# A change to a kernel

A Trainium2 kernel in raw Bass. Each change is traced through the code before it is run; then its result is given, and at the end why.

## The inputs

From the reference program:

~~~python
D_MODEL = 1024
BATCH = 1
SEQ = 512
DEPTH = 1
HG_HEADS = 4
HG_KDIM = 128
HG_VDIM = 128
HG_WIDTH = HG_HEADS * HG_VDIM
HG_FDIM = HG_HEADS * HG_KDIM
HG_CHUNK = 64
ATT_HEADS = 4
ATT_HEAD_DIM = 128
ATT_WIDTH = ATT_HEADS * ATT_HEAD_DIM
IDX_HEADS = 8
IDX_DIM = 64
INDEX_TOPK_MAX = 256
QUERY_BLOCK = 128
D_MIX = HG_WIDTH + ATT_WIDTH
ROPE_THETA = 500000.0
ROPE_FRACTION = 4
D_FF = -(-8 * D_MODEL // (3 * 256)) * 256
N_MOD = 6
EPS = 1e-6
IN_SIZES = (HG_FDIM, HG_FDIM, HG_WIDTH, HG_WIDTH,
            ATT_WIDTH, ATT_WIDTH, ATT_WIDTH,
            IDX_HEADS * IDX_DIM, IDX_DIM, IDX_HEADS)
D_IN = sum(IN_SIZES)
kernel_name = "hymba_hgrn2_dsa_block"
_drawn_inputs = setup_inputs
def setup_inputs(seed: int = 0) -> dict:
    key = jax.random.key(seed)
    ks = jax.random.split(key, 20)
    nrm = lambda k, shape, s: jax.random.normal(k, shape, jnp.float32) * s
    gain = lambda k, shape: 1.0 + 0.02 * jax.random.normal(k, shape, jnp.float32)
    x = nrm(ks[0], (BATCH, SEQ, D_MODEL), 1.0)
    c = nrm(ks[1], (BATCH, D_MODEL), 1.0)
    positions = (jnp.arange(SEQ, dtype=jnp.int32)[None, :]
                 + jax.random.randint(ks[2], (BATCH, 1), 0, 4096, dtype=jnp.int32))
    return {
        "x": x,
        "c": c,
        "positions": positions,
        "w_ada": nrm(ks[3], (DEPTH, D_MODEL, N_MOD * D_MODEL), 0.5 * D_MODEL ** -0.5),
        "b_ada": nrm(ks[4], (DEPTH, N_MOD * D_MODEL), 0.01),
        "norm_pre_mix": gain(ks[5], (DEPTH, D_MODEL)),
        "norm_post_mix": gain(ks[6], (DEPTH, D_MODEL)),
        "norm_pre_ffn": gain(ks[7], (DEPTH, D_MODEL)),
        "norm_post_ffn": gain(ks[8], (DEPTH, D_MODEL)),
        "w_in": nrm(ks[9], (DEPTH, D_MODEL, D_IN), D_MODEL ** -0.5),
        "hgrn_lower_bound": nrm(ks[10], (DEPTH + 1, HG_FDIM), 1.0),
        "hgrn_out_norm": gain(ks[11], (DEPTH, HG_WIDTH)),
        "idx_k_norm_w": gain(ks[12], (DEPTH, IDX_DIM)),
        "idx_k_norm_b": nrm(ks[13], (DEPTH, IDX_DIM), 0.02),
        "w_out": nrm(ks[14], (DEPTH, D_MIX, D_MODEL), D_MIX ** -0.5),
        "w_ffn_in": nrm(ks[15], (DEPTH, D_MODEL, 2 * D_FF), D_MODEL ** -0.5),
        "w_ffn_out": nrm(ks[16], (DEPTH, D_FF, D_MODEL), D_FF ** -0.5),
    }
def setup_inputs(seed=0):
    import zlib
    import numpy as np
    out = dict(_drawn_inputs(seed))
    spreads = {}
    factors = {'b_ada': 3.092,
     'norm_pre_mix': 4.832,
     'norm_post_mix': 8.0,
     'norm_pre_ffn': 22.583,
     'norm_post_ffn': 35.699,
     'hgrn_out_norm': 8.0,
     'idx_k_norm_w': 8.0,
     'idx_k_norm_b': 8.0}
    for name, (base, spread) in spreads.items():
        noise = np.random.default_rng([zlib.crc32(name.encode()), seed]).standard_normal(out[name].shape)
        drawn = base * np.exp(spread * noise) if base else spread * noise
        out[name] = __import__('jax').numpy.asarray(drawn.astype(out[name].dtype))
    for name, factor in factors.items():
        out[name] = (out[name] * factor).astype(out[name].dtype)
    return out
~~~

## The kernel

This version passes the check below. Parts that the changes do not touch are left out, as marked.

~~~python
from contextlib import ExitStack
import numpy as np
import concourse.bass as bass
from concourse import mybir
P = 128
D_MODEL = 1024
SEQ = 512
HG_HEADS = 4
ATT_HEADS = 4
HEAD = 128
IDX_HEADS = 8
IDX_DIM = 64
TOPK = min(256, SEQ // 4)
D_FF = -(-8 * D_MODEL // (3 * 256)) * 256
ROPE_THETA = 500000.0
EPS = 1e-6
KT = D_MODEL // P
TT = SEQ // P
FT = D_FF // P
COL_Q, COL_F, COL_I, COL_G = 0, 512, 1024, 1536
COL_AQ, COL_AK, COL_AV, COL_IQ, COL_IK = 2048, 2560, 3072, 3584, 4096
IK_COLS = IDX_DIM + IDX_HEADS
D_IN = COL_IK + IK_COLS
G_IDX, G_HG, G_ATT, G_OUT, G_FIN, G_FOUT = 0, 5, 21, 33, 41, 85
N_GROUPS = G_FOUT + FT
U_HG, U_ATT, U_OUT, U_FIN, U_FOUT = (1, 1, 1, 2), (5, 5, 5), (9, 9, 9, 6), (11, 11, 11, 8), (22, 22, 22, 19)
ADA_COLS = 512
START_ADA, HG_ADA = KT, 2 * HG_HEADS
LEVELS = 10
ROUNDS = TOPK // 8
NEG = -1e30
TAKEN = -3e38
C_BADA, C_PRE_MIX, C_POST_MIX, C_PRE_FFN, C_POST_FFN, C_ONORM, C_LB = 0, 48, 56, 64, 72, 80, 84
N_PRM = 92
def build(nc, x, c, positions, w_ada, b_ada, norm_pre_mix, norm_post_mix, norm_pre_ffn, norm_post_ffn, w_in,
          hgrn_lower_bound, hgrn_out_norm, idx_k_norm_w, idx_k_norm_b, w_out, w_ffn_in, w_ffn_out, rope_const, out):
    f32, f32r, u32, i32 = mybir.dt.float32, mybir.dt.float32r, mybir.dt.uint32, mybir.dt.int32
    ALU, ACT = mybir.AluOpType, mybir.ActivationFunctionType
    ds = bass.ds
    ctx = ExitStack()
    with ctx:
        def sb(name, cols, dt=f32, parts=P):
            return ctx.enter_context(nc.sbuf_tensor(name, [parts, cols], dt))
        def sem(name):
            return ctx.enter_context(nc.semaphore(name))
# ... lines 46 to 51 left out
        res = sb("res", 5376)
        score = sb("score", 1152)
        bias = sb("bias", 1280)
        rope = sb("rope", 2048)
        adaw = sb("adaw", 4 * ADA_COLS)
        ada_rows = sb("ada_rows", ADA_COLS)
        silu_pad = sb("silu_pad", KT * 32)
        row_sel = sb("row_sel", 4)
        gate_ffn = sb("gate_ffn", D_MODEL)
        masks = sb("masks", 5 * P)
        ident = sb("ident", P)
        ones = sb("ones", P)
        dup = sb("dup", P)
        swap_head = sb("swap_head", 32, parts=32)
        swap_idx = sb("swap_idx", P)
        prm_rows = sb("prm_rows", P)
        c_rows = sb("c_rows", P, parts=KT)
        prm = sb("prm", N_PRM)
        rc = sb("rc", 4)
        knorm = sb("knorm", 2)
# ... lines 72 to 81 left out
        mx, nmx, rs, ri = sb("mx", TT), sb("nmx", TT), sb("rs", TT), sb("ri", TT)
        def part(t, at, n=SEQ):
            return t[:, at:at + n]
        f_, q_sig, q_raw, g_sig, g_raw, q_f, k_b, tot, i_t, i_tok, o_sq, o_rstd, o_n = (
            part(act, n * SEQ) for n in range(13))
        att_hg = act[:, 13 * SEQ:13 * SEQ + 2560]
        at_diag = att_hg.rearrange("p (c x) -> p c x", x=SEQ + P)[:, :, 0:P]
# ... lines 89 to 93 left out
        ang = [part(act, 7168 + SEQ * n) for n in range(4)]
        pos_i = part(act, 9216)
        pos, turn_fix = part(act, 5120), part(act, 5632)
        f_w, g_w = part(act, 9216), part(act, 9728)
        xr = part(res, 0, TT * D_MODEL)
        iq = part(res, 0, 2048)
        ik, ikw, r_tmp = part(res, 2048), part(res, 2560), part(res, 3072)
        relu = [part(res, 3584), part(res, 4096)]
        r_tmp2 = part(res, 4608)
        pt = part(res, 0, 2048)
        aq, ak, av, av_tok = part(res, 2048), part(res, 2560), part(res, 3072), part(res, 3584)
        p_off = [4096, 4224, 4480, 4864]
        probs = [part(res, p_off[t], P * (t + 1)) for t in range(TT)]
        gate_mix = part(score, 0, 1024)
        s_off = [None, 0, 256, 640]
        b_off = [0, 128, 384, 768]
        sc_t = [None] + [part(score, s_off[t], P * (t + 1)) for t in range(1, TT)]
        bias_t = [part(bias, b_off[t], P * (t + 1)) for t in range(TT)]
        cos_h, sin_h, cos_i, sin_i = (part(rope, n * SEQ) for n in range(4))
# ... lines 113 to 115 left out
        ps = [ctx.enter_context(nc.psum_tensor(f"ps{b}", [P, SEQ], f32)) for b in range(8)]
# ... lines 117 to 125 left out
        ada_used, mod_ok, scale_ok = sem("ada_used"), sem("mod_ok"), sem("scale_ok")
# ... lines 127 to 130 left out
        ang_step, sin_ok = sem("ang_step"), sem("sin_ok")
# ... lines 132 to 134 left out
        idx_swap, idx_t, idx_ok = sem("idx_swap"), sem("idx_t"), sem("idx_ok")
        ikm_mm, ikc_ok, iksq_ok, ikv_mm, ikln, ikr_ok = (sem(n) for n in (
            "ikm_mm", "ikc_ok", "iksq_ok", "ikv_mm", "ikln", "ikr_ok"))
        ikn_step, ikn_ok, ikd_mm, ik_ok, wt_mm, wt_ok = (sem(n) for n in (
            "ikn_step", "ikn_ok", "ikd_mm", "ik_ok", "wt_mm", "wt_ok"))
        sc_mm, sc_relu, sc_acc, causal_ok = sem("sc_mm"), sem("sc_relu"), sem("sc_acc"), sem("causal_ok")
        top_max, top_rep, bias_ok = sem("top_max"), sem("top_rep"), sem("bias_ok")
        f_sig, f_ok, hp_ok, q_ok, i_raw, iv_mm, iv_ok, g_ok = (sem(n) for n in (
            "f_sig", "f_ok", "hp_ok", "q_ok", "i_raw", "iv_mm", "iv_ok", "g_ok"))
        outer_out = sem("outer_out")
        lvl_ready, lvl_mm, lvl_out, tot_ok = sem("lvl_ready"), sem("lvl_mm"), sem("lvl_out"), sem("tot_ok")
        o_mm, osq_ok, oss_mm, oln_ok, ors_ok, on_ok, hg_out = (sem(n) for n in (
            "o_mm", "osq_ok", "oss_mm", "oln_ok", "ors_ok", "on_ok", "hg_out"))
        a_raw, a_swap, a_t, a_rope, v_mm, v_ok = (sem(n) for n in ("a_raw", "a_swap", "a_t", "a_rope", "v_mm", "v_ok"))
        lg_mm, lg_ok, nm_ok, exp_ok, ri_ok, p_ok, pt_mm, pt_ok, pv_mm, att_out = (sem(n) for n in (
            "lg_mm", "lg_ok", "nm_ok", "exp_ok", "ri_ok", "p_ok", "pt_mm", "pt_ok", "pv_mm", "att_out"))
        raw_taken, tile_done, yb_ok = sem("raw_taken"), sem("tile_done"), sem("yb_ok")
        gc_ok, diag_ok, gate_mm, gate_ok = sem("gc_ok"), sem("diag_ok"), sem("gate_mm"), sem("gate_ok")
        xs_hi, xs_ok = sem("xs_hi"), sem("xs_ok")
# ... lines 154 to 159 left out
        def idx_slot(n):
            return (n + 3) % 4, (1 if n == 4 else 0)
        @block.sync
        def _(sp):
            def wait_apart(s, value):
                sp.wait_ge(s, value)
                sp.sem_inc(sp_waits, 1)
# ... lines 167 to 176 left out
            for k in range(START_ADA):
                if k >= len(start_slot):
                    sp.wait_ge(ada_used, k - len(start_slot) + 1)
                sp.dma_start(start_slot[k % len(start_slot)],
                             w_ada[0][k * P:(k + 1) * P, 0:4 * ADA_COLS]).then_inc(start_loaded[k], 16)
# ... lines 182 to 185 left out
            def load_cols(src, col, n, slot):
                sp.dma_start(w_raw[slot][:, 0:KT * n].rearrange("p (k n) -> p k n", k=KT),
                             src[0].rearrange("(k p) n -> p k n", p=P)[:, :, ds(col, n)]).then_inc(w_loaded[slot], 16)
            def load_rows(src, k, slot):
                sp.dma_start(w_raw[slot][:, :], src[0][ds(k * P, P), :]).then_inc(w_loaded[slot], 16)
# ... lines 191 to 195 left out
            def load_hg(h, j):
                wait_apart(lo_ok, h * 4 + (j + 2))
                load_cols(w_in, h * P + hg_cols[j], P, j)
            def load_att(h, j):
                wait_apart(lo_ok, h * 3 + (G_ATT - 2 + j))
                load_cols(w_in, h * P + (COL_AQ, COL_AK, COL_AV)[j], P, j)
            def load_out(k):
                sp.wait_ge(lo_ok, G_OUT - 2 + min(k, 2) if k < 4 else G_OUT - 3 + k)
                load_rows(w_out, k, k % 4)
            def ada_half(half, at, n):
                return w_ada[0].rearrange("(k p) n -> p k n", p=P)[:, 4 * half:4 * half + 4, ds(at, n)]
            def load_gates_ada(h, half):
                wait_apart(ada_used, h * 2 + (START_ADA + half))
                slot = adaw[:, :].rearrange("p (k n) -> p k n", k=4)
                for n, col in enumerate((16, 40)):
                    sp.dma_start(slot[:, :, n * 2 * P:(n + 1) * 2 * P],
                                 ada_half(half, h * 2 * P + col * P, 2 * P)).then_inc(ada_loaded, 16)
            def load_norm_ada(h, half):
                if half == 0:
                    sp.wait_ge(ada_used, START_ADA + HG_ADA + (2 * h - 1 if h else 0))
                elif h == 0:
                    sp.wait_ge(o_mm, HG_HEADS)
                else:
                    sp.wait_ge(ada_used, START_ADA + HG_ADA + 2 * h)
                slot, done = ((adaw[:, :], ada_loaded), (ada_late, late_loaded))[half]
                sp.dma_start(slot.rearrange("p (k n) -> p k n", k=4),
                             ada_half(half, (24 + 4 * h) * P, ADA_COLS)).then_inc(done, 16)
# ... lines 223 to 282 left out
        def _(pool):
            steps = [0]
            def step(ins):
                steps[0] += 1
                ins.then_inc(const_step, 1)
                pool.wait_ge(const_step, steps[0])
            step(pool.memset(ones[:, :], 1.0))
            step(pool.memset(eps[:, :], EPS))
            step(pool.affine_select(out=ident[:, :], in_=ones[:, :], compare_op=ALU.is_equal, fill=0.0, base=0,
                                    pattern=[[-1, P]], channel_multiplier=1))
            step(pool.memset(silu_pad[:, :], 0.0))
            step(pool.memset(row_sel[:, :], 0.0))
            step(pool.affine_select(out=row_sel[:, :], in_=row_sel[:, :], compare_op=ALU.not_equal, fill=1.0, base=0,
                                    pattern=[[-32, 4]], channel_multiplier=1))
            for half in range(2):
                step(pool.tensor_copy(dup[0:IDX_DIM, half * IDX_DIM:(half + 1) * IDX_DIM],
                                      ident[0:IDX_DIM, 0:IDX_DIM]))
            step(pool.memset(swap_head[:, :], 0.0))
            for lo in range(2):
                step(pool.affine_select(out=swap_head[:, 16 * lo:16 * lo + 16], in_=swap_head[:, 16 * lo:16 * lo + 16],
                                        compare_op=ALU.not_equal, fill=1.0, base=0 if lo else -16,
                                        pattern=[[-1, 16]], channel_multiplier=1))
            step(pool.memset(swap_idx[:, :], 0.0))
            for lo in range(2):
                v = swap_idx[:, :].rearrange("p (b n) -> p b n", b=2)[:, :, 8 * lo:8 * lo + 8]
                step(pool.affine_select(out=v, in_=v, compare_op=ALU.not_equal, fill=1.0, base=0 if lo else -8,
                                        pattern=[[-IDX_DIM, 2], [-1, 8]], channel_multiplier=1))
            step(pool.memset(bias_t[0], 0.0))
            step(pool.affine_select(out=bias_t[0], in_=bias_t[0], compare_op=ALU.is_ge, fill=NEG, base=0,
                                    pattern=[[-1, P]], channel_multiplier=1))
            pool.memset(top8[:, :], 0.0).then_inc(consts, 1)
            def level_mask(n):
                h, nb = 1 << n, P >> (n + 1)
                m = masks[:, n * P:(n + 1) * P]
                v = m.rearrange("p (b two h) -> p b two h", b=nb, two=2)
                step(pool.memset(m, 1.0))
                step(pool.memset(v[:, :, 0, :], 0.0))
                step(pool.affine_select(out=m, in_=m, compare_op=ALU.is_ge, fill=0.0, base=0,
                                        pattern=[[-2 * h, nb], [0, 2 * h]], channel_multiplier=1))
                step(pool.affine_select(out=m, in_=m, compare_op=ALU.is_ge, fill=0.0, base=h - 1,
                                        pattern=[[2 * h, nb], [0, 2 * h]], channel_multiplier=-1))
            for m in range(5):
                level_mask(m)
            pool.sem_inc(masks_ok, 1)
        @block.scalar
        def _(sc):
            def split_hi(slot, use, free, n=1024):
                sc.wait_ge(w_loaded[slot], use * 16 + 16)
                if free is not None:
                    sc.wait_ge(group_done, free)
                sc.activation(w_hi[slot][:, 0:n], w_raw[slot][:, 0:n], ACT.Copy).then_inc(hi_ok, 1)
            sc.wait_ge(c_mm, 1)
            sc.wait_ge(const_step, 4)
            sc.activation(silu_pad[:, :].rearrange("p (k m) -> p k m", k=KT)[:, :, 0], ps[6][:, 0:KT],
                          ACT.Silu).then_inc(silu_ok, 1)
            def row_stats(seen, t):
                n = TT * seen + t
                if seen:
                    sc.wait_ge(res_ok, 2 * (t + 1))
                    sc.wait_ge(ysq_ok, 2 * min(t + 2, TT))
                else:
                    sc.wait_ge(x_loaded[t], 16)
# ... lines 345 to 353 left out
            def norm_hi(seen, shift_at, scale_cols):
                for k in range(0, KT, 2):
                    n = KT * seen + k
                    sc.wait_ge(xt_mm, n + 2)
                    if k >= 4:
                        sc.wait_ge(hlo_ok, n - 2)
                    sc.activation(h32[(k + 1) % 4], ps[k + 1][:, :], ACT.Identity, scale=scale_cols[:, k + 1:k + 2],
                                  bias=mod[:, shift_at + k + 1:shift_at + k + 2]).then_inc(h32_odd, 1)
                    sc.wait_ge(h32_even, n // 2 + 1)
                    sc.activation(h_hi[:, k * SEQ:(k + 1) * SEQ], h32[k % 4], ACT.Copy).then_inc(hhi_ok, 1)
                    sc.wait_ge(h32_odd, n // 2 + 1)
                    sc.activation(h_hi[:, (k + 1) * SEQ:(k + 2) * SEQ], h32[(k + 1) % 4], ACT.Copy).then_inc(hhi_ok, 1)
            nc.scalar.preload_act_table_set("natural_log_exp_and_others")
            sc.wait_ge(const_step, 2)
            for t in range(TT):
                row_stats(0, t)
            def sines(n):
                sc.wait_ge(ang_step, (12, 14, 25, 27)[n])
                sc.activation((cos_i, sin_i, cos_h, sin_h)[n], ang[(2, 3, 0, 1)[n]], ACT.Sin).then_inc(sin_ok, 1)
            split_hi(3, 0, None)
            split_hi(0, 0, None)
            sc.wait_ge(scale_ok, 1)
            norm_hi(0, 0, scale_mix)
            for n in range(5):
                rows = IK_COLS if n == 4 else P
                sc.wait_ge(group_done, n + 1)
                sc.activation(ikw[0:rows, :] if n == 4 else iq[:, n * SEQ:(n + 1) * SEQ], ps[n % 2][0:rows, :],
                              ACT.Copy).then_inc(acc_free[n % 2], 1)
                if n < 3:
                    slot, use = idx_slot(n + 2)
# ... lines 384 to 397 left out
            def hg_f(hh):
                sc.wait_ge(group_done, hh * 4 + (G_HG + 1))
                if not (isinstance(hh, int) and hh == 0):
                    sc.wait_ge(raw_taken, hh)
                sc.activation(f_, ps[1][:, :], ACT.Sigmoid).then_inc(f_sig, 1)
                split_hi(2, hh + U_HG[2], hh * 4 + 4)
            def hg_q(hh):
                sc.wait_ge(group_done, hh * 4 + (G_HG + 2))
                sc.activation(q_sig, ps[0][:, :], ACT.Sigmoid)
                sc.activation(q_raw, ps[0][:, :], ACT.Copy).then_inc(q_ok, 1)
                split_hi(3, hh + U_HG[3], hh * 4 + 5)
            def hg_i(hh):
                sc.wait_ge(group_done, hh * 4 + (G_HG + 3))
                sc.activation(i_t, ps[1][:, :], ACT.Copy).then_inc(i_raw, 1)
                split_hi(0, hh + (U_HG[0] + 1), hh * 4 + 6)
            def hg_g(hh):
                sc.wait_ge(group_done, hh * 4 + (G_HG + 4))
                sc.activation(g_sig, ps[0][:, :], ACT.Sigmoid)
                sc.activation(g_raw, ps[0][:, :], ACT.Copy).then_inc(g_ok, 1)
                split_hi(1, hh + (U_HG[1] + 1), hh * 4 + 7)
            def level_32(h):
                sc.wait_ge(lvl_mm, h * LEVELS + 7)
                sc.wait_ge(lvl_out, h * 6 + 6)
                pv = ps[2][:, :].rearrange("p (c t) -> p c t", c=TT)
                sc.activation(at_diag[0:32, :, 32:64], pv[0:32, :, 32:64], ACT.Copy)
                sc.activation(at_diag[64:96, :, 96:128], pv[64:96, :, 96:128], ACT.Copy).then_inc(outer_out, 1)
            def level_64(h):
                sc.wait_ge(lvl_mm, h * LEVELS + 8)
                pv = ps[3][:, :].rearrange("p (c t) -> p c t", c=TT)
                sc.activation(at_diag[0:64, :, 64:128], pv[0:64, :, 64:128], ACT.Copy).then_inc(outer_out, 1)
            def outer_levels(h):
                sc.wait_ge(lvl_mm, h * LEVELS + 9)
                sc.activation(att_hg[:, P:2 * P], ps[2][:, 0:P], ACT.Copy)
                sc.activation(att_hg[:, 2 * SEQ + 3 * P:3 * SEQ], ps[2][:, P:2 * P], ACT.Copy).then_inc(outer_out, 1)
                sc.wait_ge(lvl_mm, h * LEVELS + 10)
                sc.activation(att_hg[:, 0:2 * SEQ].rearrange("p (c t) -> p c t", c=2)[:, :, 2 * P:4 * P],
                              ps[3][:, :].rearrange("p (c t) -> p c t", c=2), ACT.Copy).then_inc(outer_out, 1)
            def att_raw(h, js=(0, 1, 2)):
                for j, dst in ((j, (aq, ak, av)[j]) for j in js):
                    sc.wait_ge(group_done, h * 3 + (G_ATT + j + 1))
                    sc.activation(dst, ps[(1, 0, 1)[j]][:, :], ACT.Copy).then_inc(a_raw, 1)
                    if j == 0:
                        split_hi(2, h + U_ATT[2], h * 3 + 21)
                    else:
                        split_hi(j - 1, h + (U_ATT[j - 1] + 1), h * 3 + (G_ATT + j))
            def ada_out(bank, done, before):
                sc.wait_ge(ada_used, done)
                if before is not None:
                    sc.wait_ge(ada_sum, before)
                sc.activation(ada_rows[:, :], ps[bank][:, :], ACT.Copy).then_inc(rows_ok, 1)
            def hg_body(h, last):
                sc.wait_ge(iv_mm, h + 1)
                sc.activation(i_tok, ps[6][:, :], ACT.Copy).then_inc(iv_ok, 1)
                if last:
                    att_raw(0, (0,))
                    ada_out(5, h * 2 + (START_ADA + 2), h)
                    level_32(h)
                    att_raw(0, (1,))
                else:
                    hg_f(h + 1)
                    hg_q(h + 1)
                    ada_out(5, h * 2 + (START_ADA + 2), h)
                    level_32(h)
                    hg_i(h + 1)
                level_64(h)
                outer_levels(h)
                sc.wait_ge(o_mm, h + 1)
                sc.activation(o_sq, ps[7][:, :], ACT.Square).then_inc(osq_ok, 1)
                if last:
                    att_raw(0, (2,))
                else:
                    hg_g(h + 1)
                nc.scalar.preload_act_table_set("natural_log_exp_and_others")
                sc.wait_ge(oss_mm, h + 1)
                sc.activation(o_rstd, ps[4][:, :], ACT.Ln, scale=1.0 / HEAD, bias=eps[:, :]).then_inc(oln_ok, 1)
                sc.wait_ge(oln_ok, h + 1)
                sc.activation(o_rstd, o_rstd, ACT.Exp, scale=-0.5).then_inc(ors_ok, 1)
# ... lines 475 to 481 left out
            sc.wait_ge(ikd_mm, 1)
            sc.activation(ik, ps[6][:, :], ACT.Copy).then_inc(ik_ok, 1)
            hg_i(0)
            hg_g(0)
            n = 0
            for t in range(1, TT):
                for h in range(IDX_HEADS):
                    sc.wait_ge(sc_mm, n + 1)
                    if n >= 2:
                        sc.wait_ge(sc_acc, n - 1)
                    sc.activation(relu[n % 2][:, 0:P * (t + 1)], ps[2 + n % 4][:, 0:P * (t + 1)],
                                  ACT.Relu).then_inc(sc_relu, 1)
                    n += 1
            with sc.Fori(0, HG_HEADS - 1) as h:
                hg_body(h, False)
            hg_body(HG_HEADS - 1, True)
            def split_x_hi(k):
                tile_k = slice(k * SEQ, (k + 1) * SEQ)
                sc.activation(h_hi[:, tile_k], mix[:, tile_k], ACT.Copy).then_inc(xs_hi, 1)
            def att_body(h, last):
                if last:
                    for k in range(4):
                        split_x_hi(k)
                        if k in (1, 2):
                            split_hi(1 + k, U_OUT[1 + k], G_OUT)
                sc.wait_ge(v_mm, h + 1)
                sc.activation(av_tok, ps[6][:, :], ACT.Copy).then_inc(v_ok, 1)
                def put_pt(t):
                    sc.wait_ge(pt_mm, h * 4 + (t + 1))
                    sc.activation(pt.rearrange("p (s t) -> p s t", s=TT)[:, 0:t + 1, t * P:(t + 1) * P],
                                  ps[4 + t % 2][:, 0:P * (t + 1)].rearrange("p (s t) -> p s t", s=t + 1),
                                  ACT.Copy).then_inc(pt_ok, 1)
                for t in range(TT):
                    sc.wait_ge(nm_ok, h * 4 + (t + 1))
# ... lines 516 to 529 left out
            for n in range(4):
                sc.wait_ge(gate_mm, 4 * n + 4)
                dst = (gate_mix if n < 2 else gate_ffn)[:, (n % 2) * SEQ:(n % 2 + 1) * SEQ]
                sc.activation(dst, ps[(2, 3, 4, 6)[n]][:, :], ACT.Copy).then_inc(gate_ok, 1)
            with sc.Fori(1, ATT_HEADS - 1) as h:
                att_body(h, False)
# ... lines 536 to 589 left out
        def _(ve):
            V = nc.vector
            def wait_apart(s, value):
                ve.wait_ge(s, value)
                ve.sem_inc(ve_waits, 1)
            def split_lo(g, slot, n=1024):
                ve.wait_ge(hi_ok, g + 1)
                V.tensor_tensor(w_lo[slot][:, 0:n], w_raw[slot][:, 0:n], w_hi[slot][:, 0:n].bitcast(f32),
                                ALU.subtract).then_inc(lo_ok, 1)
            def split_x_lo(k):
                ve.wait_ge(xs_hi, k + 1)
                part_k = slice(k * SEQ, (k + 1) * SEQ)
                V.tensor_tensor(h_lo[:, part_k], mix[:, part_k], h_hi[:, part_k].bitcast(f32),
                                ALU.subtract).then_inc(xs_ok, 1)
# ... lines 604 to 608 left out
            def astep(ins):
                steps[0] += 1
                ins.then_inc(ang_step, 1)
                ve.wait_ge(ang_step, steps[0])
            def norm_rows(seen, t):
                ve.wait_ge(rstd_ok, TT * seen + t + 1)
                V.tensor_scalar(xn[:, t * D_MODEL:(t + 1) * D_MODEL], xr[:, t * D_MODEL:(t + 1) * D_MODEL],
                                rstd[:, t:t + 1], None, ALU.mult).then_inc(xn_ok, 1)
# ... lines 617 to 634 left out
                def lo(k):
                    ve.wait_ge(hhi_ok, KT * seen + k + 1)
                    V.tensor_tensor(h_lo[:, k * SEQ:(k + 1) * SEQ], h32[k % 4],
                                    h_hi[:, k * SEQ:(k + 1) * SEQ].bitcast(f32), ALU.subtract).then_inc(hlo_ok, 1)
# ... lines 639 to 679 left out
            def rotate(dst, partner, cos, sin, n, t1, t2):
                V.tensor_tensor(t1, dst, cos, ALU.mult)
                V.tensor_tensor(t2, partner, sin, ALU.mult).then_inc(idx_t, 1)
                ve.wait_ge(idx_t, n + 1)
                V.tensor_tensor(dst, t1, t2, ALU.add).then_inc(idx_ok, 1)
# ... lines 685 to 713 left out
            for t in range(1, TT):
                for h in range(IDX_HEADS):
# ... lines 716 to 718 left out
                    if h == 0:
                        V.tensor_scalar(sc_t[t], r, w, None, ALU.mult).then_inc(sc_acc, 1)
                    else:
                        ve.wait_ge(sc_acc, n)
# ... lines 723 to 733 left out
            def head_tail(h):
                V.tensor_copy(hp_out[:, :], hg_par[:, ds(h * 3 + 2, 1)]).then_inc(hp_ok, 1)
                ve.wait_ge(ors_ok, h + 1)
                V.tensor_tensor(o_n, ps[7][:, :], o_rstd, ALU.mult).then_inc(on_ok, 1)
                ve.wait_ge(on_ok, h + 1)
                ve.wait_ge(hp_ok, h * 2 + (2 if isinstance(h, int) and h == HG_HEADS - 1 else 3))
                V.scalar_tensor_tensor(out=mix[:, ds(h * SEQ, SEQ)], in0=o_n, scalar=hp_out[:, :], in1=g_w,
                                       op0=ALU.mult, op1=ALU.mult).then_inc(hg_out, 1)
                ve.wait_ge(hg_out, h + 1)
            def hg_body(h):
                def find_eight(n):
                    t = n % 3 + 1
                    if not (isinstance(h, int) and h == 0 and n < 3):
                        wait_apart(top_rep, h * 12 + (n - 2))
                    V.max(top8[:, 8 * (t - 1):8 * t], sc_t[t]).then_inc(top_max, 1)
                def take_eight(n):
                    t = n % 3 + 1
                    wait_apart(top_max, h * 12 + (n + 1))
                    V.match_replace(out=sc_t[t], in_to_replace=top8[:, 8 * (t - 1):8 * t], in_values=sc_t[t],
                                    imm_value=TAKEN).then_inc(top_rep, 1)
                V.tensor_copy(hp[:, :], hg_par[:, ds(h * 3, 2)]).then_inc(hp_ok, 1)
                ve.wait_ge(f_sig, h + 1)
                ve.wait_ge(hp_ok, 1 if isinstance(h, int) and h == 0 else h * 2)
                V.tensor_scalar(f_w, f_, hp[:, 0:1], hp[:, 1:2], ALU.mult, ALU.add).then_inc(f_ok, 1)
                ve.wait_ge(f_ok, h + 1)
# ... lines 759 to 764 left out
                for st in range(LEVELS):
                    half = 0 if st == 0 else 1 << (st - 1)
                    ve.wait_ge(lvl_mm, h * LEVELS + (st + 1))
                    if st == 0:
                        V.tensor_tensor(q_f, q_f, f_w, ALU.mult).then_inc(lvl_ready, 1)
                    elif st < LEVELS - 1:
                        nb = SEQ // (2 * half)
# ... lines 772 to 777 left out
                                        tv[:, :, 0:1].to_broadcast([P, nb, half]), ALU.mult)
                        V.tensor_tensor(kv[:, :, 0, :], kv[:, :, 0, :],
                                        tv[:, :, 1:2].to_broadcast([P, nb, half]), ALU.mult).then_inc(lvl_ready, 1)
                        nxt = tot[:, t_off:t_off + nb]
                        V.tensor_tensor(nxt, tv[:, :, 0], tv[:, :, 1], ALU.mult).then_inc(tot_ok, 1)
                        src, t_off = nxt, t_off + nb
                    rounds = ((0,), (), (1,), (2, 3), (4,), (5, 6), (7,), (8, 9), (10,), (11,))[st]
                    for n in rounds:
                        find_eight(n)
                    pv = ps[2 + st % 2][:, :].rearrange("p (c t) -> p c t", c=TT)
                    if st == 0:
                        V.tensor_tensor(at_diag, pv, ident[:, None, :].to_broadcast([P, TT, P]),
                                        ALU.mult).then_inc(lvl_out, 1)
                    elif st < 6:
                        m = masks[:, None, (st - 1) * P:st * P].bitcast(u32).to_broadcast([P, TT, P])
                        wait_apart(lvl_out, h * 6 + st)
                        V.copy_predicated(at_diag, m, pv).then_inc(lvl_out, 1)
                    if st == 1:
                        if not (isinstance(h, int) and h == 0):
                            head_tail(h - 1)
                        ve.wait_ge(g_ok, h + 1)
                        V.tensor_tensor(g_w, g_raw, g_sig, ALU.mult).then_inc(raw_taken, 1)
                    if st == 8:
                        ve.wait_ge(ada_sum, h + 1)
                        V.tensor_tensor(mod[:, ds(h * 2 + 16, 2)], ps[5][:, 0:2], prm[:, ds(h * 2 + 16, 2)], ALU.add)
                        V.tensor_tensor(mod[:, ds(h * 2 + 40, 2)], ps[5][:, 2:4], prm[:, ds(h * 2 + 40, 2)],
# ... lines 804 to 816 left out
            def adaln_set(h):
                ve.wait_ge(ada_sum, h + (HG_HEADS + 1))
                V.tensor_tensor(mod[:, ds(h * 4 + 24, 4)], ps[6][:, 0:4], prm[:, ds(h * 4 + 24, 4)],
                                ALU.add).then_inc(mod_ok, 1)
            def att_body(h, first, last):
# ... lines 822 to 839 left out
                def normalise(t):
                    ve.wait_ge(exp_ok, h * 4 + (t + 1))
                    V.reciprocal(ri[:, t:t + 1], rs[:, t:t + 1]).then_inc(ri_ok, 1)
                    ve.wait_ge(ri_ok, h * 4 + (t + 1))
                    V.tensor_scalar(probs[t], probs[t], ri[:, t:t + 1], None, ALU.mult).then_inc(p_ok, 1)
                for t in range(TT):
                    wait_apart(lg_mm, h * 4 + (t + 1))
# ... lines 847 to 911 left out
            def swiglu(i, v):
                ve.wait_ge(silu_done[v], i + 1)
                ve.wait_ge(group_done, i * 4 + (G_FIN + 2 * v + 2))
                V.tensor_tensor(act[:, ds(i * 2 * SEQ + v * SEQ, SEQ)], silu_g[v], ps[2 * v + 1][:, :],
                                ALU.mult).then_inc(act_ok[v], 1)
# ... lines 917 to 921 left out
            def split_act(k, slot):
                at = slice(slot * SEQ, (slot + 1) * SEQ)
                if isinstance(k, int) and k < 4:
                    ve.wait_ge(h_free, k + 1)
                else:
                    ve.wait_ge(group_done, k + (G_FOUT - 3))
                V.tensor_copy(h_hi[:, at], act[:, ds(k * SEQ, SEQ)]).then_inc(xs_hi, 1)
                ve.wait_ge(xs_hi, k + (KT + 1))
                V.tensor_tensor(h_lo[:, at], act[:, ds(k * SEQ, SEQ)], h_hi[:, at].bitcast(f32),
                                ALU.subtract).then_inc(xs_ok, 1)
# ... lines 932 to 956 left out
        def _(te):
            mm = nc.tensor.matmul
            def feature_step(k, slot, bank, rows=P, freeing=False):
                wh = w_hi[slot][:, k * rows:(k + 1) * rows]
                wl = w_lo[slot][:, k * rows:(k + 1) * rows]
                hh, hl = h_hi[:, k * SEQ:(k + 1) * SEQ], h_lo[:, k * SEQ:(k + 1) * SEQ]
                for n, (a, b) in enumerate(((wh, hh), (wh, hl), (wl, hh))):
                    last = mm(ps[bank][0:rows, :], a, b, start=(k == 0 and n == 0), stop=(k == KT - 1 and n == 2))
                if k == KT - 1:
                    last.then_inc(group_done, 1)
                elif freeing:
                    last.then_inc(h_free, 1)
            def feature_group(g, slot, bank, rows=P, h_count=None, freeing=False):
                te.wait_ge(lo_ok, g + 1)
                for k in range(KT):
                    if h_count is not None:
                        te.wait_ge(hlo_ok, h_count + k + 1)
                    feature_step(k, slot, bank, rows, freeing and k < 4)
            def row_tile(slot, x_slot, t, first=False, last_one=False):
                at = x_slot * SEQ + t * P
                xh, xl = h_hi[:, at:at + P], h_lo[:, at:at + P]
                for b in range(2):
                    wh, wl = (w[slot][:, b * SEQ:(b + 1) * SEQ] for w in (w_hi, w_lo))
                    for n, (a, w) in enumerate(((xh, wh), (xh, wl), (xl, wh))):
                        last = mm(ps[2 * t + b][:, :], a, w, start=(first and n == 0), stop=(last_one and n == 2))
                return last
            def row_group(g, slot, x_slot, count, first=False):
                te.wait_ge(lo_ok, g + 1)
                te.wait_ge(xs_ok, count)
                for t in range(TT):
                    last = row_tile(slot, x_slot, t, first)
                last.then_inc(group_done, 1)
            def last_rows(g0, slots, x_slots, count):
                for t in range(TT):
                    for n in range(4):
                        if t == 0:
                            te.wait_ge(lo_ok, g0 + n + 1)
                            te.wait_ge(xs_ok, count + n + 1)
                        last = row_tile(slots[n], x_slots[n], t, last_one=(n == 3))
                        if t == TT - 1:
                            last.then_inc(group_done, 1)
                        elif n == 3:
                            last.then_inc(tile_done, 1)
# ... lines 1000 to 1006 left out
            def transpose_tile(k, t):
                return nc.tensor.transpose(ps[k][:, t * P:(t + 1) * P],
                                           xn[:, t * D_MODEL + k * P:t * D_MODEL + (k + 1) * P], ident[:, :])
            def ada_mm(bank, strip, k, w, first, last_one):
                return mm(ps[bank][strip * 32:(strip + 1) * 32, :], silu_pad[:, k * 32:(k + 1) * 32], w, start=first,
                          stop=last_one)
            def ada_half(bank, half, w):
                for strip in range(4):
                    last = ada_mm(bank, strip, 4 * half + strip, w[:, strip * ADA_COLS:(strip + 1) * ADA_COLS],
                                  half == 0, half == 1)
                last.then_inc(ada_used, 1)
# ... lines 1018 to 1023 left out
            for k in range(START_ADA):
                te.wait_ge(start_loaded[k], 16)
                w = start_slot[k % len(start_slot)]
                for strip in range(4):
                    last = ada_mm(7, strip, k, w[:, strip * ADA_COLS:(strip + 1) * ADA_COLS], k == 0,
                                  k == START_ADA - 1)
                last.then_inc(ada_used, 1)
            te.wait_ge(start_rows, 1)
            for r in range(4):
# ... lines 1033 to 1039 left out
            def idx_partner(n):
                te.wait_ge(acc_free[n % 2], n // 2 + 1)
                if n:
                    te.wait_ge(idx_ok, n)
                mm(ps[6][:, :], swap_idx[:, :], iq[:, n * SEQ:(n + 1) * SEQ], start=True,
                   stop=True).then_inc(idx_swap, 1)
            for n in range(5):
                if n >= 2:
# ... lines 1048 to 1051 left out
            def hg_project(hh, start, end):
                for j, k in ((s // KT, s % KT) for s in range(start, end)):
                    if k == 0:
                        te.wait_ge(lo_ok, hh * 4 + (G_HG + j + 1))
                        if j >= 2:
                            te.wait_ge((f_sig, q_ok)[j - 2], hh + 1)
                        elif isinstance(hh, int) and hh == 0:
                            te.wait_ge(acc_free[1 - j], 2 + j)
                        else:
                            te.wait_ge((i_raw, g_ok)[j], hh)
                    feature_step(k, j, 1 - j % 2)
            def att_project(h, start, end):
                for j, k in ((s // KT, s % KT) for s in range(start, end)):
                    if k == 0:
                        te.wait_ge(lo_ok, h * 3 + (G_ATT + j + 1))
                        if isinstance(h, int) and h == 0:
                            te.wait_ge((i_raw, g_ok, a_raw)[j], (HG_HEADS, HG_HEADS, 1)[j])
                        elif j != 1:
                            te.wait_ge(a_raw, h * 3 + j // 2)
                    feature_step(k, j, 1 - j % 2)
            def ada_sums(bank):
                for c in range(4):
                    last = mm(ps[bank][:, c:c + 1], ada_rows[:, c * P:(c + 1) * P], ones[:, 0:1], start=True, stop=True)
                last.then_inc(ada_sum, 1)
# ... lines 1076 to 1081 left out
            te.wait_ge(idx_ok, 4)
            mm(ps[6][kd, :], ones[kd, kd], ikw[kd, :], start=True, stop=True).then_inc(ikm_mm, 1)
            hg_project(0, 0, 8)
            te.wait_ge(iksq_ok, 1)
            te.wait_ge(ikc_ok, 1)
            mm(ps[6][kd, :], ones[kd, kd], relu[0][kd, :], start=True, stop=True).then_inc(ikv_mm, 1)
            hg_project(0, 8, 16)
            te.wait_ge(ikn_ok, 1)
            mm(ps[6][kd, :], swap_idx[kd, kd], r_tmp[kd, :], start=True, stop=True).then_inc(idx_swap, 1)
            hg_project(0, 16, 20)
            te.wait_ge(idx_ok, 5)
            mm(ps[6][:, :], dup[kd, :], r_tmp[kd, :], start=True, stop=True).then_inc(ikd_mm, 1)
            hg_project(0, 20, 32)
            te.wait_ge(ik_ok, 1)
            n = 0
            for t in range(1, TT):
                for h in range(IDX_HEADS):
# ... lines 1099 to 1101 left out
                    mm(ps[2 + n % 4][:, 0:P * (t + 1)], iq[rows, (h // 2) * SEQ + t * P:(h // 2) * SEQ + (t + 1) * P],
                       ik[rows, 0:P * (t + 1)], start=True, stop=True).then_inc(sc_mm, 1)
                    n += 1
            te.wait_ge(sc_relu, 24)
            def hg_body(h, last_head):
                def level(st):
                    te.wait_ge(lvl_ready, h * LEVELS + (st + 1))
                    if 2 <= st < 8:
                        te.wait_ge(lvl_out, h * 6 + (st - 1))
                    elif st >= 8:
                        te.wait_ge(outer_out, h * 4 + (st - 7))
                    bank = ps[2 + st % 2]
                    if st < 8:
                        for t in range(TT):
                            tt = slice(t * P, (t + 1) * P)
                            last = mm(bank[:, tt], k_b[:, tt], q_f[:, tt], start=True, stop=True)
                    elif st == 8:
                        for b in range(2):
                            last = mm(bank[:, b * P:(b + 1) * P], k_b[:, 2 * b * P:(2 * b + 1) * P],
                                      q_f[:, (2 * b + 1) * P:(2 * b + 2) * P], start=True, stop=True)
                    else:
                        for b in range(2):
                            last = mm(bank[:, b * 2 * P:(b + 1) * 2 * P], k_b[:, b * P:(b + 1) * P],
                                      q_f[:, 2 * P:4 * P], start=True, stop=True)
                    last.then_inc(lvl_mm, 1)
                def project(n):
                    if last_head:
                        att_project(0, n * 24 // 32, (n + 3 if n < 27 else n + 2) * 24 // 32)
                    else:
                        hg_project(h + 1, n, n + 3 if n < 27 else n + 2)
                te.wait_ge(i_raw, h + 1)
                for t in range(TT):
                    last = nc.tensor.transpose(ps[6][:, t * P:(t + 1) * P], i_t[:, t * P:(t + 1) * P], ident[:, :])
                last.then_inc(iv_mm, 1)
                project(0)
                for st in range(8):
                    level(st)
                    if st in (1, 3):
                        te.wait_ge(ada_loaded, h * 64 + (32 if st == 1 else 64))
                        if st == 1:
                            te.wait_ge(mod_ok, h + 1)
                        ada_half(5, st // 2, adaw)
                    elif st == 7:
                        te.wait_ge(rows_ok, h + 1)
                        ada_sums(5)
                    project(3 + 3 * st)
                level(8)
                project(27)
                level(9)
                project(29)
                te.wait_ge(iv_ok, h + 1)
                te.wait_ge(lvl_out, h * 6 + 6)
                te.wait_ge(outer_out, h * 4 + 4)
                for s in range(TT):
                    last = mm(ps[7][:, s * P:SEQ], i_tok[:, s * P:(s + 1) * P],
                              att_hg[:, s * SEQ + s * P:(s + 1) * SEQ], start=(s == 0), stop=(s == TT - 1))
                last.then_inc(o_mm, 1)
                if last_head:
                    att_project(0, 23, 24)
                else:
                    hg_project(h + 1, 31, 32)
                te.wait_ge(osq_ok, h + 1)
                mm(ps[4][:, :], ones[:, :], o_sq, start=True, stop=True).then_inc(oss_mm, 1)
            with te.Fori(0, HG_HEADS - 1) as h:
                hg_body(h, False)
            hg_body(HG_HEADS - 1, True)
            def att_body(h, first, last):
                def partner(n, src):
                    te.wait_ge(a_raw, h * 3 + (n + 1))
                    if n:
                        te.wait_ge(a_rope, h * 2 + n)
                    te.sem_inc(te_waits, 1)
                    mm(ps[6][0:32, :], swap_head[:, :], src[0:32, :], start=True, stop=True).then_inc(a_swap, 1)
                def logits(t):
                    if t >= 2:
                        te.wait_ge(lg_ok, h * 4 + (t - 1))
                    mm(ps[2 + t % 2][:, 0:P * (t + 1)], aq[:, t * P:(t + 1) * P], ak[:, 0:P * (t + 1)], start=True,
                       stop=True).then_inc(lg_mm, 1)
                def fill(start, end):
                    if not last:
                        att_project(h + 1, start, end)
                def out_fill(k):
                    if last:
                        te.wait_ge(lo_ok, G_OUT + k + 1)
                        te.wait_ge(xs_ok, k + 1)
                        row_tile(k, k, 0, first=(k == 0))
# ... lines 1188 to 1237 left out
            for n in range(16):
                mm(ps[(2, 3, 4, 6)[n // 4]][:, (n % 4) * P:(n % 4 + 1) * P], ones[:, :], diag[:, n * P:(n + 1) * P],
                   start=True, stop=True).then_inc(gate_mm, 1)
            with te.Fori(1, ATT_HEADS - 1) as h:
                att_body(h, False, False)
# ... lines 1243 to 1263 left out
            def fin_pass(i, first, last=False):
                for u in range(4):
                    if not first:
                        te.wait_ge(act_ok[u // 2], i)
                    feature_group(i * 4 + (G_FIN + u), u, u, h_count=KT if first and u == 0 else None,
                                  freeing=last and u == 3)
# ... lines 1270 to 1290 left out
_INS = ["x", "c", "positions", "w_ada", "b_ada", "norm_pre_mix", "norm_post_mix", "norm_pre_ffn", "norm_post_ffn",
        "w_in", "hgrn_lower_bound", "hgrn_out_norm", "idx_k_norm_w", "idx_k_norm_b", "w_out", "w_ffn_in", "w_ffn_out"]
def rope_constants():
    rc = np.zeros((P, 4), np.float32)
    rc[:, 1] = rc[:, 3] = 1.0
    for at, dim in ((0, HEAD), (2, IDX_DIM)):
        half = dim // 8
        freq = (np.float32(ROPE_THETA) ** (-np.arange(half, dtype=np.float32) / np.float32(half))).astype(np.float32)
        for start in range(0, P, dim):
            for j in range(half):
                rc[start + j, at:at + 2] = freq[j], -1.0
                rc[start + half + j, at:at + 2] = freq[j], 1.0
    return rc
def kernel(**inputs):
# ... lines 1305 to 1310 left out
    for name, a in given.items():
        arrays[f"in_{name}"] = a
        args.append(nc.dram_tensor(f"in_{name}", a.shape, mybir.dt.from_np(a.dtype), kind="ExternalInput").ap())
    out = nc.dram_tensor("out_0", (1, SEQ, D_MODEL), mybir.dt.float32, kind="ExternalOutput").ap()
# ... lines 1315 to 1318 left out
~~~

## The check

Each version is built for the chip and then run in the instruction-level simulator with its race detector on. The run must end, and the outputs must be finite and agree with the reference within bounds. A version can fail by a data race, a semaphore race, a deadlock, NaN or inf, wrong values, a read of memory that it has not written, or a refusal by the build. The simulator fills memory that was never written with NaN and refuses most reads of bytes that still belong to an earlier tile.

## Change 1, to the kernel above

~~~diff
--- before.py
+++ after.py
@@ -59,6 +59,7 @@
         row_sel = sb("row_sel", 4)
         gate_ffn = sb("gate_ffn", D_MODEL)
         masks = sb("masks", 5 * P)
+        block_masks = sb("block_masks", 6 * 32)
         ident = sb("ident", P)
         ones = sb("ones", P)
         dup = sb("dup", P)
@@ -100,6 +101,7 @@
         ik, ikw, r_tmp = part(res, 2048), part(res, 2560), part(res, 3072)
         relu = [part(res, 3584), part(res, 4096)]
         r_tmp2 = part(res, 4608)
+        blk = part(res, 5120, P)
         pt = part(res, 0, 2048)
         aq, ak, av, av_tok = part(res, 2048), part(res, 2560), part(res, 3072), part(res, 3584)
         p_off = [4096, 4224, 4480, 4864]
@@ -141,7 +143,7 @@
         top_max, top_rep, bias_ok = sem("top_max"), sem("top_rep"), sem("bias_ok")
         f_sig, f_ok, hp_ok, q_ok, i_raw, iv_mm, iv_ok, g_ok = (sem(n) for n in (
             "f_sig", "f_ok", "hp_ok", "q_ok", "i_raw", "iv_mm", "iv_ok", "g_ok"))
-        outer_out = sem("outer_out")
+        outer_out, blk_out, at_zero = sem("outer_out"), sem("blk_out"), sem("at_zero")
         lvl_ready, lvl_mm, lvl_out, tot_ok = sem("lvl_ready"), sem("lvl_mm"), sem("lvl_out"), sem("tot_ok")
         o_mm, osq_ok, oss_mm, oln_ok, ors_ok, on_ok, hg_out = (sem(n) for n in (
             "o_mm", "osq_ok", "oss_mm", "oln_ok", "ors_ok", "on_ok", "hg_out"))
@@ -323,7 +325,14 @@
                                         pattern=[[2 * h, nb], [0, 2 * h]], channel_multiplier=-1))
             for m in range(5):
                 level_mask(m)
+            for j in range(4):
+                rows = slice(32 * j, 32 * j + 32)
+                step(pool.tensor_copy(block_masks[rows, 0:32], ident[rows, rows]))
+                step(pool.tensor_copy(block_masks[rows, 32:192].rearrange("p (m c) -> p m c", m=5),
+                                      masks[rows, :].rearrange("p (m c) -> p m c", m=5)[:, :, rows]))
             pool.sem_inc(masks_ok, 1)
+            pool.wait_ge(ada_used, START_ADA)
+            pool.memset(at_diag, 0.0).then_inc(at_zero, 1)
         @block.scalar
         def _(sc):
             def split_hi(slot, use, free, n=1024):
@@ -417,14 +426,19 @@
                 split_hi(1, hh + (U_HG[1] + 1), hh * 4 + 7)
             def level_32(h):
                 sc.wait_ge(lvl_mm, h * LEVELS + 7)
+                pv = ps[2][:, 0:P].rearrange("p (c t) -> p c t", c=TT)
+                sc.activation(at_diag[0:32, :, 32:64], pv[0:32, :, :], ACT.Copy)
+                sc.activation(at_diag[64:96, :, 96:128], pv[64:96, :, :], ACT.Copy).then_inc(outer_out, 1)
                 sc.wait_ge(lvl_out, h * 6 + 6)
-                pv = ps[2][:, :].rearrange("p (c t) -> p c t", c=TT)
-                sc.activation(at_diag[0:32, :, 32:64], pv[0:32, :, 32:64], ACT.Copy)
-                sc.activation(at_diag[64:96, :, 96:128], pv[64:96, :, 96:128], ACT.Copy).then_inc(outer_out, 1)
+                bv = blk.rearrange("p (c t) -> p c t", c=TT)
+                for j in range(4):
+                    rows = slice(32 * j, 32 * j + 32)
+                    last_copy = sc.activation(at_diag[rows, :, rows], bv[rows, :, :], ACT.Copy)
+                last_copy.then_inc(blk_out, 1)
             def level_64(h):
                 sc.wait_ge(lvl_mm, h * LEVELS + 8)
-                pv = ps[3][:, :].rearrange("p (c t) -> p c t", c=TT)
-                sc.activation(at_diag[0:64, :, 64:128], pv[0:64, :, 64:128], ACT.Copy).then_inc(outer_out, 1)
+                pv = ps[3][:, 0:2 * P].rearrange("p (c t) -> p c t", c=TT)
+                sc.activation(at_diag[0:64, :, 64:128], pv[0:64, :, :], ACT.Copy).then_inc(outer_out, 1)
             def outer_levels(h):
                 sc.wait_ge(lvl_mm, h * LEVELS + 9)
                 sc.activation(att_hg[:, P:2 * P], ps[2][:, 0:P], ACT.Copy)
@@ -492,6 +506,7 @@
                     sc.activation(relu[n % 2][:, 0:P * (t + 1)], ps[2 + n % 4][:, 0:P * (t + 1)],
                                   ACT.Relu).then_inc(sc_relu, 1)
                     n += 1
+            sc.wait_ge(at_zero, 1)
             with sc.Fori(0, HG_HEADS - 1) as h:
                 hg_body(h, False)
             hg_body(HG_HEADS - 1, True)
@@ -784,14 +799,16 @@
                     rounds = ((0,), (), (1,), (2, 3), (4,), (5, 6), (7,), (8, 9), (10,), (11,))[st]
                     for n in rounds:
                         find_eight(n)
-                    pv = ps[2 + st % 2][:, :].rearrange("p (c t) -> p c t", c=TT)
+                    pv = ps[2 + st % 2][:, 0:P].rearrange("p (c t) -> p c t", c=TT)
+                    bv = blk.rearrange("p (c t) -> p c t", c=TT)
+                    m = block_masks[:, None, min(st, 5) * 32:(min(st, 5) + 1) * 32]
                     if st == 0:
-                        V.tensor_tensor(at_diag, pv, ident[:, None, :].to_broadcast([P, TT, P]),
-                                        ALU.mult).then_inc(lvl_out, 1)
+                        if not (isinstance(h, int) and h == 0):
+                            ve.wait_ge(blk_out, h)
+                        V.tensor_tensor(bv, pv, m.to_broadcast([P, TT, 32]), ALU.mult).then_inc(lvl_out, 1)
                     elif st < 6:
-                        m = masks[:, None, (st - 1) * P:st * P].bitcast(u32).to_broadcast([P, TT, P])
                         wait_apart(lvl_out, h * 6 + st)
-                        V.copy_predicated(at_diag, m, pv).then_inc(lvl_out, 1)
+                        V.copy_predicated(bv, m.bitcast(u32).to_broadcast([P, TT, 32]), pv).then_inc(lvl_out, 1)
                     if st == 1:
                         if not (isinstance(h, int) and h == 0):
                             head_tail(h - 1)
@@ -1111,10 +1128,17 @@
                     elif st >= 8:
                         te.wait_ge(outer_out, h * 4 + (st - 7))
                     bank = ps[2 + st % 2]
-                    if st < 8:
+                    if st < 7:
+                        ahead = 32 if st == 6 else 0
                         for t in range(TT):
-                            tt = slice(t * P, (t + 1) * P)
-                            last = mm(bank[:, tt], k_b[:, tt], q_f[:, tt], start=True, stop=True)
+                            for j in (0, 2) if st == 6 else range(4):
+                                at = t * P + 32 * j
+                                last = mm(bank[32 * j:32 * j + 32, t * 32:(t + 1) * 32], k_b[:, at:at + 32],
+                                          q_f[:, at + ahead:at + ahead + 32], start=True, stop=True)
+                    elif st == 7:
+                        for t in range(TT):
+                            last = mm(bank[0:64, t * 64:(t + 1) * 64], k_b[:, t * P:t * P + 64],
+                                      q_f[:, t * P + 64:(t + 1) * P], start=True, stop=True)
                     elif st == 8:
                         for b in range(2):
                             last = mm(bank[:, b * P:(b + 1) * P], k_b[:, 2 * b * P:(2 * b + 1) * P],
@@ -1152,6 +1176,7 @@
                 te.wait_ge(iv_ok, h + 1)
                 te.wait_ge(lvl_out, h * 6 + 6)
                 te.wait_ge(outer_out, h * 4 + 4)
+                te.wait_ge(blk_out, h + 1)
                 for s in range(TT):
                     last = mm(ps[7][:, s * P:SEQ], i_tok[:, s * P:(s + 1) * P],
                               att_hg[:, s * SEQ + s * P:(s + 1) * SEQ], start=(s == 0), stop=(s == TT - 1))
~~~

### Trace

1. The hunks in order:
   - New SBUF buffer `block_masks`, 192 f32 columns.
   - New view `blk = part(res, 5120, P)`, columns 5120 to 5247 of `res`.
   - New semaphores `blk_out` and `at_zero`.
   - Pool builds `block_masks` from the diagonal blocks of `ident` and `masks`, then waits `ada_used` and zeroes `at_diag`.
   - `level_32` and `level_64` on ScalarE read compact PSUM columns. `level_32` also copies `blk` into the diagonal blocks of `at_diag` and increments `blk_out`.
   - ScalarE waits `at_zero` before the head loop.
   - VectorE stages 0 to 5 write `blk` instead of `at_diag`.
   - TensorE levels 0 to 7 issue smaller matmuls, and the `o_mm` group waits `blk_out`.

2. `block_masks`. For j = 2, `rows` is 64:96. The copy reads `ident[64:96, 64:96]` and `masks[64:96, m*128+64 : m*128+96]`. Output and input share partitions, so no Pool core needs another core's rows. Each copy passes through `step`, which waits for completion. `masks_ok` follows the last one. VectorE reads the buffer in `hg_body`; its wait on `masks_ok` would be in omitted lines, but that semaphore's increment still follows the mask construction. The layout is ident at 0:32 and mask m at 32(m+1), while stage `st` reads `min(st, 5) * 32`. Stage 1 therefore gets mask 0 and stage 5 mask 4, as before.

3. Levels 0 to 5 on TensorE. For t = 1, j = 2, `at` is 192 and the output is `bank[64:96, 32:64]` from `k_b[:, 192:224]` and `q_f[:, 192:224]`. K is 128 and M is 32; the output starts at partition 64, which the Trainium skill's tensor engine page allows as a column tile. Each matmul has `start=True`, which clears bits only, and no group accumulates across instructions. The compact columns 0:128 match `ps[2 + st % 2][:, 0:P]`. Every quadrant is written before VectorE reads it, because the last matmul increments `lvl_mm` and, per that page, matmuls complete in program order.

4. Level 6 writes quadrants 0 and 2 only, with `ahead = 32`. ScalarE reads `pv[0:32]` and `pv[64:96]` only, so the two quadrants without fresh values are not consumed. Level 7 writes partitions 0:64, columns 0:256, and `level_64` reads exactly those. These accesses match.

5. Does moving the `lvl_out` wait below the first copies create a bank conflict? Level 6 on bank 2 itself waits `lvl_out >= h*6+5`, so VectorE's stage 4 read of bank 2 is finished. Stage 5 reads bank 3, and VectorE stage 6 does not read `pv`. Level 8 reuses bank 2 after `outer_out >= h*4+1`, and level 9 reuses bank 3 after `outer_out >= h*4+2`. No conflict arises there.

6. `blk` reuse. For h = 0 stage 0 writes it first. Stages 1 to 5 follow `wait_apart(lvl_out, h*6+st)`. ScalarE waits `lvl_out >= h*6+6` and copies, and the last copy increments `blk_out`. VectorE at h = 1 waits `blk_out >= 1`, at h = 3 it waits 3. The ScalarE queue is strict FIFO, so the earlier three copies precede the counted one, and TensorE waits `blk_out >= h+1` before reading `at_diag`. The counts are consistent, and no wait precedes its own producer.

7. `at_diag` across heads. TensorE reads it in the `o_mm` group. ScalarE waits `o_mm >= h+1` in the same head before it goes on, so its writes for h + 1 are ordered after that read.

8. The Pool memset of `at_diag` is new. `att_hg` starts at `act` column 13*512 = 6656, and chunks step by 640. The zeroed columns are 6656:6784, 7296:7424, 7936:8064 and 8576:8704. Who else uses those columns while the memset may run? `ang = [part(act, 7168 + SEQ * n) for n in range(4)]` gives:
   - `ang[0]` 7168:7680, which contains 7296:7424;
   - `ang[1]` 7680:8192, which contains 7936:8064;
   - `ang[2]` 8192:8704, which contains 8576:8704;
   - `ang[3]` 8704:9216, no overlap.

9. When are the angles read? `sines(n)` reads `ang[2]`, `ang[3]`, `ang[0]`, `ang[1]` on ScalarE after `ang_step` 12, 14, 25, 27. The function is defined after the `row_stats` calls, and the printed lines from there to `norm_hi(0, 0, scale_mix)` contain no call. The calls thus follow `sc.wait_ge(scale_ok, 1)`. `scale_ok` guards the modulation scales, which come from the start groups that raise `ada_used` to 8. The Sin reads are therefore not before `ada_used` reaches 8.

10. Is the memset ordered with those reads? Pool's only data wait is `pool.wait_ge(ada_used, START_ADA)`, value 8. TensorE makes the eighth increment after `te.wait_ge(start_loaded[k], 16)` and its matmuls, and that path has no `sin_ok` or `ang_step`. So nothing places the Sin reads before the memset. The other direction would need ScalarE or VectorE to wait `at_zero`. The only wait on it is `sc.wait_ge(at_zero, 1)` just before `with sc.Fori(0, HG_HEADS - 1)`, far after the Sin instructions in ScalarE's queue. It orders later copies only.

11. Could the unseen part of `angles` close this? The diff adds no wait on `at_zero` to it, and `ang_step` increments cannot depend on a semaphore that is new here. The Pool write and the ScalarE read of `act` columns 7296:7424, for one, stay unordered. VectorE's writes of `ang` meet the same memset, with nothing printed that orders the two.

12. The values suffer as well: a memset landing after the angles are written zeroes part of them, and angles written after the memset leave nonzero values in blocks such as the lower off-diagonal ones, which no later copy overwrites. That is a consequence of the same overlap and would appear later than the race itself.

13. Forecast. The compact levels, `blk` and the masks hold up. The fault to be met first is the Pool memset of `at_diag` against the `ang` slices in the same `act` columns, with no semaphore path between the memset and the Sin reads. The race detector should report it on any schedule; wrong values rank behind it.

Verdict before the run: it fails with a data race (chance of passing: 4 in 100).

### Result

The version failed with a data race.

~~~text
RaceCondition: Single-core race (core 0)
WRITE(act) without proper synchronization with prior op WRITE(act) which is Pool instruction #51, but this WRITE is only synchronized with Pool instructions through #22.
Prior Instruction I-510 :  PL Memset wait:S[ada_used]>=8 out=[dt.float32@act_set+6656:[[11264, 128], [640, 4], [1, 128]]] mode=Const constant=0  update:S[at_zero]++1
Current Instruction I-1355 : DVE TensorScalarPtr wait:S[ang_step]>=2 out=[dt.float32@act_set+8192:[[11264, 128], [1, 512]]] in=[dt.float32@act_set+8704:[[11264, 128], [1, 512]], 0.15915494309189535] op0=AluOpType.mult reverse0=False op1=AluOpType.bypass reverse1=False apply_transpose=False is_tensor_scalar_addr=False is_scalar_tensor_tensor=False is_tensor_tensor_scan=False negate_second_output=False  update:S[ang_step]++1
~~~

## Trying a fix

Step 11 already names this pair: Pool `Memset` I-510, fourth block 8576:8704, against VectorE's I-1355 write of `ang[2]`, 8192:8704. `ada_used` 8 precedes the angle work. `sc_relu` 24 follows it and the indexer, and precedes ScalarE's `at_zero` wait, so waiting there closes no cycle.

~~~diff
--- before.py
+++ after.py
@@ -332,5 +332,5 @@
                                       masks[rows, :].rearrange("p (m c) -> p m c", m=5)[:, :, rows]))
             pool.sem_inc(masks_ok, 1)
-            pool.wait_ge(ada_used, START_ADA)
+            pool.wait_ge(sc_relu, 24)
             pool.memset(at_diag, 0.0).then_inc(at_zero, 1)
         @block.scalar
~~~

The 24th Relu follows the Sin reads and, through `ang_step` 27, likely every angle write, so the memset comes last. `sc_relu` receives exactly 3 * 8 increments before ScalarE waits on `at_zero`, hence no deadlock. VectorE now writes `blk`, not `at_diag`, so its head work stays clear of the memset. What remains is a hidden conflict at `res` 5120:5248 or a left-out `masks_ok` wait; both look unlikely. Chance of passing: 85 in 100.

The patched version passed the check.

The run confirms the repair in the simulator; the patched version was not run on a chip. It cures the fault with more order than the reported pair needs: the clear now waits for all 24 Relus, which read PSUM and write `res`, not `act`. A wait on `sin_ok` for all four Sin instructions would be another place, and it rests on left-out lines for other uses of these columns. "`ada_used` 8 precedes the angle work" is too strong: no printed line orders the angle writes after it. That the 24th Relu follows the Sin reads rests on left-out calls.

## Why change 1 failed

Two engines' accesses to the same bytes, at least one of them a write, need an order made by semaphores, directly or through a chain. The Trainium skill's architecture page calls unsynchronized access to the same memory a real hazard, and the message reports one such pair of writes. In the old kernel stage 0 rewrote all of `at_diag` from VectorE, so no Pool write entered these columns.

A chip could be harmed (not run): angles left in the fourth block survive where no copy rewrites, such as `at_diag[32:64, 3, 0:32]`, and the `o_mm` matmul reads them.

The trace in hindsight. The forecast before the run was right. Steps 8 and 10 decided it: the column overlap and the lone `ada_used` wait. Steps 11 and 13 put the Sin reads first; the message names VectorE's write instead, which step 11 adds at its end.

Step 2 is false in "no Pool core needs another core's rows": cores count from the operand's start, so the copy of rows 64:96 runs on cores 0 and 1, while cores 4 and 5 wrote those mask rows. The `step` wait after each instruction closes it.

Step 9 rests on left-out lines for the source of `scale_ok`; the printed lines do put the `sines` calls after the wait on it. The wrong values of step 12 have the same cause, and the patched version does not have them.

To carry over. When a new instruction on another engine writes a buffer early, list every alias of its bytes. Check that semaphores, directly or through a chain, put each earlier use before the write and each later use after it, not merely that the later reader waits for the write.
